# A change to a kernel

A Trainium2 kernel in Tile. Each change is traced through the code before it is run; then its result is given, and at the end why.

## The inputs

From the reference program:

~~~python
D_MODEL = 1024
BATCH = 1
SEQ = 256
DEPTH = 2
N_HEADS = 16
HEAD_DIM = D_MODEL // N_HEADS
MOBA_BLOCK = 256
MOBA_TOPK = 3
Q_CHUNK = 32
ROPE_THETA = 10000.0
RWKV_HEAD = 64
RWKV_HEADS = D_MODEL // RWKV_HEAD
DECAY_LORA = 64
AAA_LORA = 64
GATE_LORA = 128
LNX_EPS = 64e-5
D_FF = ((8 * D_MODEL // 3 + 127) // 128) * 128
CONV_WIDTH = 3
N_MIXERS = 2
N_ATTN_LAYERS = (DEPTH + N_MIXERS - 1) // N_MIXERS
N_RWKV_LAYERS = DEPTH // N_MIXERS
RMS_EPS = 1e-6
kernel_name = 'moba_rwkv7_convffn_hybrid'
_first_inputs = setup_inputs
_narrow_inputs = setup_inputs
~~~

The reference program's inputs, by name, type and shape:

~~~text
x: float32 [1, 256, 1024]
norm_mix: float32 [2, 1024]
norm_ffn: float32 [2, 1024]
norm_final: float32 [1024]
attn_w_qkv: float32 [1, 1024, 3072]
attn_w_o: float32 [1, 1024, 1024]
rwkv_mu: float32 [1, 6, 1024]
rwkv_w_rkv: float32 [1, 3, 1024, 1024]
rwkv_w0: float32 [1, 1024]
rwkv_w1: float32 [1, 1024, 64]
rwkv_w2: float32 [1, 64, 1024]
rwkv_a0: float32 [1, 1024]
rwkv_a1: float32 [1, 1024, 64]
rwkv_a2: float32 [1, 64, 1024]
rwkv_g1: float32 [1, 1024, 128]
rwkv_g2: float32 [1, 128, 1024]
rwkv_k_k: float32 [1, 1024]
rwkv_k_a: float32 [1, 1024]
rwkv_r_k: float32 [1, 16, 64]
rwkv_lnx_w: float32 [1, 1024]
rwkv_lnx_b: float32 [1, 1024]
rwkv_w_o: float32 [1, 1024, 1024]
ffn_w_gate: float32 [2, 1024, 2816]
ffn_w_up: float32 [2, 1024, 2816]
ffn_conv_w: float32 [2, 3, 2816]
ffn_conv_b: float32 [2, 2816]
ffn_w_down: float32 [2, 2816, 1024]
~~~

## The kernel

This version passes the check below. Parts that the changes do not touch are left out, as marked.

~~~python
import math
from contextlib import ExitStack, nullcontext
from itertools import chain
import concourse.bass as bass
import concourse.tile as tile
from concourse import mybir
F32 = mybir.dt.float32
F32R = mybir.dt.float32r
I32 = mybir.dt.int32
AF = mybir.ActivationFunctionType
OP = mybir.AluOpType
AX = mybir.AxisListType.X
S, D, H, N, FF = 256, 1024, 16, 64, 2816
KT, FT, C = D // 128, FF // 128, 128
NB = 17
RMS_EPS, LNX_EPS = 1e-6, 64e-5
DEC = math.exp(-0.5)
NEG = -1e30
VEC = {}
_o = 0
for _n, _w in (("mix0", 8), ("mix1", 8), ("ffn0", 8), ("ffn1", 8), ("final", 8), ("mu", 48), ("w0", 8), ("a0", 8),
               ("k_k", 8), ("k_a", 8), ("r_k", 8), ("lnx_w", 8), ("lnx_b", 8), ("cw0", 66), ("cw1", 66),
# ... lines 23 to 25 left out
NVEC = _o
CON = {}
# ... lines 28 to 32 left out
NCON = _o
class Ring:
    def __init__(self, tl, n, width):
        self.tl, self.n, self.w, self.i = tl, n, width, 0
    def next(self):
        i = self.i % self.n
        self.i += 1
        return self.tl[:, i * self.w:(i + 1) * self.w]
def weave(gens, *others):
    gens, others, live = list(gens), list(others), []
    while gens or live or others:
        if gens:
            live.append(gens.pop(0))
        for group in (live, others):
            for g in list(group):
                try:
                    next(g)
                except StopIteration:
                    group.remove(g)
class Trunk:
    def __init__(self, ctx, tc, a):
        self.tc, self.nc, self.a = tc, tc.nc, a
        nc = self.nc
        pool = lambda n, b, **k: ctx.enter_context(tc.tile_pool(name=n, bufs=b, **k))
        self.cst = pool("cst", 1)
        self.rawp = pool("rawp", 4)
        self.wp = pool("wp", 4)
        self.bp = pool("bp", NB)
        self.wk = pool("wk", 2)
        self.psum = pool("psum", 4, space=bass.MemoryType.PSUM)
        self.h = self.cst.tile([128, KT, S], F32, name="h")
        self.con = self.cst.tile([128, NCON], F32, name="con")
        self.vec = self.cst.tile([128, NVEC], F32, name="vec")
        self.eps = self.cst.tile([128, 3], F32, name="eps")
        nc.vector.memset(self.eps[:, 0:1], RMS_EPS)
        nc.vector.memset(self.eps[:, 1:2], LNX_EPS)
    def table(self, func, after):
        self.nc.scalar.activation(self.eps[:, 2:3], after[:, 0:1], func, scale=0.0)
    def b(self, shape, dt=F32, name="b"):
        return self.bp.tile(shape, dt, name=name, tag="b")
    def acc(self, shape):
        return self.psum.tile(shape, F32, name="acc", tag="acc")
    def pt(self, shape):
        return self.psum.tile(shape, F32, name="pt", tag="pt", bufs=2)
    def pu(self, shape):
        return self.psum.tile(shape, F32, name="pu", tag="pu", bufs=2)
    def t1(self, name="t1"):
        return self.wk.tile([128, S], F32, name=name, tag="t1", bufs=4)
    def t2(self, name="t2"):
        return self.wk.tile([128, 2, S], F32, name=name, tag="t2", bufs=3)
    def v(self, name, i):
        o = VEC[name] + i
        return self.vec[:, o:o + 1]
    def c(self, name, lo=0, n=128):
        o = CON[name] + lo
        return self.con[:, o:o + n]
    def raw(self):
        return self.rawp.tile([128, 1024], F32, name="raw")
    def pieces(self, dram, n, own=0, after=False, fine=0):
        for i in range(n):
            raw = self.raw()
            t = (self.b if i >= n - own else self.wp.tile)([128, 2, 1024], F32R, name="whl")
            w = 512 if i < fine else 1024
            for o in range(0, 1024, w):
                r = raw[:, o:o + w]
                with self.tc.issue_after(self.dma.ins) if after else nullcontext():
                    self.dma = self.nc.sync.dma_start(r, dram[i // 2][:, i % 2 * 1024 + o:i % 2 * 1024 + o + w])
                self.split_act(t[:, 0, o:o + w], t[:, 1, o:o + w], r)
            yield t[:, 0], t[:, 1]
    def split_act(self, hi, lo, src):
        return self.nc.scalar.copy(hi, src), self.nc.vector.tensor_sub(lo, src, hi.bitcast(F32))
    def mm3(self, out, lh, ll, rh, rl, start, stop):
        mm = self.nc.tensor.matmul
        mm(out, lhsT=lh, rhs=rh, start=start, stop=False, skip_group_check=True)
        mm(out, lhsT=lh, rhs=rl, start=False, stop=False, skip_group_check=True)
        mm(out, lhsT=ll, rhs=rh, start=False, stop=stop, skip_group_check=True)
    def begin(self, gname, split=True, tok=False):
        self.g, self.tok = gname, tok
        self.ss = self.wk.tile([128, S], F32, name="ss")
        self.xhi = self.xlo = None
        if split:
            self.xhi = self.b([128, KT, S], F32R, "xhi")
            self.xlo = self.b([128, KT, S], F32R, "xlo")
        self.hg = self.b([128, KT, S], name="hg") if gname == "final" else None
    def finish(self, kt):
        nc, h = self.nc, self.h[:, kt]
        if self.xhi is not None:
            g = self.v(self.g, kt)
            nc.scalar.activation(self.xhi[:, kt], h, AF.Identity, scale=g)
            nc.vector.scalar_tensor_tensor(self.xlo[:, kt], h, g, self.xhi[:, kt].bitcast(F32),
                                           op0=OP.mult, op1=OP.subtract)
        if kt == 0:
            nc.scalar.activation(self.ss, h, AF.Square)
        elif kt < 7 or self.tok:
            sq = self.t1("sq")
            nc.scalar.activation(sq, h, AF.Square)
            nc.vector.tensor_add(self.ss, self.ss, sq)
        else:
            self.s7 = self.wk.tile([128, S], F32, name="s7", bufs=1)
            nc.scalar.activation(self.s7, h, AF.Square)
        if self.hg is not None:
            nc.scalar.activation(self.hg[:, kt], h, AF.Copy, scale=self.v(self.g, kt))
    def rstd_tok(self):
        nc = self.nc
        ps = self.pt([128, 2])
        part = [self.ss] if self.tok else [self.ss, self.s7]
        for t in range(2):
            for i, z in enumerate(part):
                nc.tensor.matmul(ps[:, t:t + 1], lhsT=z[:, t * 128:t * 128 + 128], rhs=self.c("mean", 0, 1),
                                 start=t == i == 0, stop=i == len(part) - 1, skip_group_check=True)
        r = self.wk.tile([128, 2], F32, name="rtok")
        nc.scalar.activation(r, ps, AF.Sqrt, bias=self.eps[:, 0:1])
        nc.vector.reciprocal(r, r)
        return r
    def rstd(self):
        r = self.rstd_tok()
        ps = self.pt([128, S])
        for t in range(2):
            self.nc.tensor.transpose(ps[:, t * 128:t * 128 + 128], r[:, t:t + 1].to_broadcast([128, 128]),
                                     self.c("ident"))
        return ps
    def out_proj(self, w, gname, split=True):
        nc = self.nc
        ps = []
        late = []
        for kt in range(KT):
            z = yield
# ... lines 160 to 186 left out
        for lo, n in ((0, 1), (1, 1), (2, 2), (4, 2), (6, 2)):
# ... lines 188 to 193 left out
    def attention(self, nxt="ffn0"):
        nc = self.nc
        xhi, xlo = self.xhi, self.xlo
        V = self.b([128, 2, D], name="V")
# ... lines 198 to 204 left out
        def unit(g, t):
# ... lines 206 to 217 left out
            if rt is None:
                rt = self.rstd_tok()
                self.table(AF.Exp, rt)
                cs = self.wk.tile([128, 2, 2, 64], F32, name="cs", bufs=1)
# ... lines 222 to 247 left out
        def soft(j):
# ... lines 249 to 258 left out
            st = self.wk.tile([128, 4, 2, 2], F32, name="st", bufs=4)
# ... lines 260 to 278 left out
            if j == H // 2 - 1:
                self.table(AF.Sqrt, p[:, 1])
        def mix(kt):
            po = self.pu([128, S])
            for e in range(2):
                hd, o = 2 * kt + e, slice(64 * e, 64 * e + 64)
                vv = slice(hd * 64, hd * 64 + 64)
                p = ptb[hd // 5][:, hd % 5]
                nc.tensor.matmul(po[o], lhsT=V[:, 0, vv], rhs=p[:, :256], start=True, stop=False,
                                 skip_group_check=True)
                nc.tensor.matmul(po[o, 128:], lhsT=V[:, 1, vv], rhs=p[:, 256:], start=False, stop=True,
                                 skip_group_check=True)
            self.split_act(oh[:, kt], ol[:, kt], po)
            return oh[:, kt], ol[:, kt]
        units = chain.from_iterable(unit(g, t) for g, t in ((1, 0), (1, 1), (0, 2), (1, 2)))
        for _ in chain(unit(0, 0), unit(0, 1)):
            pass
        z = []
        def early():
            for _ in range(13):
                yield
            for kt in range(4):
                z.append(mix(kt))
                yield
        oh = self.b([128, KT, S], F32R, "oh")
        ol = self.b([128, KT, S], F32R, "ol")
        weave(chain.from_iterable((soft(j), iter(())) for j in range(H // 2)), units, early())
        wo = self.out_proj(self.pieces(self.a["wo0"], KT, own=4), nxt)
        next(wo)
        for kt in range(KT):
            if kt >= 4:
                z.append(mix(kt))
            wo.send(z[kt])
    def ffn(self, l, nxt, split=True, ahead=iter(())):
        nc = self.nc
        xhi, xlo = self.xhi, self.xlo
        rs = self.wk.tile([128, S], F32, name="rs", bufs=1)
        nc.scalar.copy(rs, self.rstd())
        gb = self.b([128, 3, 2, S + 2], name="gb")
        nc.gpsimd.memset(gb[:, :, :, 0:2], 0.0)
        tmp = Ring(self.b([128, 2048], name="ftmp"), 8, 256)
        hh = [(self.b([128, 8, S], F32R, "hh"), self.b([128, 8, S], F32R, "hl")) for _ in range(3)]
        w = self.pieces(self.a[f"wgu{l}"], 2 * FT)
        for f in range(FT):
            ps = self.acc([128, 2, S])
            for u in range(2):
                hi, lo = next(w)
                for kt in range(KT):
                    k = slice(kt * 128, kt * 128 + 128)
                    self.mm3(ps[:, u], hi[:, k], lo[:, k], xhi[:, kt], xlo[:, kt], kt == 0, kt == 7)
            g = gb[:, f % 3]
            nc.vector.tensor_mul(g[:, :, 2:], ps, rs[:, None, :].to_broadcast([128, 2, S]))
            cw = lambda i: self.v(f"cw{l}", f * 3 + i)
            t = tmp.next()
            nc.scalar.activation(t, g[:, 0, 2:], AF.Identity, scale=cw(2), bias=self.v(f"cb{l}", f))
            nc.vector.scalar_tensor_tensor(t, g[:, 0, 1:S + 1], cw(1), t, op0=OP.mult, op1=OP.add)
            nc.vector.scalar_tensor_tensor(t, g[:, 0, 0:S], cw(0), t, op0=OP.mult, op1=OP.add)
            nc.scalar.activation(t, t, AF.Silu)
            nc.vector.tensor_mul(t, t, g[:, 1, 2:])
            self.split_act(hh[f // 8][0][:, f % 8], hh[f // 8][1][:, f % 8], t)
        self.table(AF.Sqrt, t)
        self.begin(nxt, split)
        w = self.pieces(self.a[f"wd{l}"], FT)
        blk = 0
        for fo in range(KT):
            ps = self.acc([128, S])
            for f in range(FT):
                if blk % 8 == 0:
                    hi, lo = next(w)
                    if blk >= 56 and blk % 16 == 8:
                        next(ahead, None)
                k = slice(blk % 8 * 128, blk % 8 * 128 + 128)
                blk += 1
                self.mm3(ps, hi[:, k], lo[:, k], hh[f // 8][0][:, f % 8], hh[f // 8][1][:, f % 8],
                         f == 0, f == FT - 1)
            nc.vector.tensor_add(self.h[:, fo], self.h[:, fo], ps)
            self.finish(fo)
    def keys_ahead(self):
        for w in self.pieces(self.a["wk"], KT, own=KT, after=True):
            self.ahead.append(w)
            yield
    def rwkv(self, nxt="ffn1"):
        nc, a, tc = self.nc, self.a, self.tc
        mm = nc.tensor.matmul
        ident, sel = self.c("ident"), self.c("sel", 0, 2)
        headr = self.wk.tile([128, 128], F32R, name="headr", bufs=1)
        nc.gpsimd.tensor_copy(headr, self.c("head"))
        wk = self.ahead
        l1 = self.b([128, 2, KT, 128], name="l1")
        nc.sync.dma_start(l1[:, 0], a["w1a1"])
        nc.sync.dma_start(l1[:, 1], a["g1"])
        l1m = self.b([128, KT, 128], name="l1m")
        for o, n in ((0, 1), (64, 4)):
            m = self.vec[:, VEC["mu"] + n * 8:VEC["mu"] + n * 8 + 8, None]
            nc.vector.tensor_mul(l1m[:, :, o:o + 64], l1[:, 0, :, o:o + 64], m.to_broadcast([128, KT, 64]))
        omk = self.wk.tile([128, KT], F32, name="omk", bufs=1)
        nc.vector.tensor_scalar(omk, self.vec[:, VEC["k_a"]:VEC["k_a"] + KT], -1.0, 1.0, op0=OP.mult, op1=OP.add)
        rs = self.rstd()
        self.table(AF.Sigmoid, rs)
        xn = self.b([128, KT, S + 1], name="xn")
        nc.gpsimd.memset(xn[:, :, 0:1], 0.0)
        xx = self.b([128, KT, S], name="xx")
        def mix(dst, n, kt):
            return nc.vector.scalar_tensor_tensor(dst, xx[:, kt], self.v("mu", n * 8 + kt), xn[:, kt, 1:],
                                                  op0=OP.mult, op1=OP.add)
        def hilo():
            return self.b([128, KT, S], F32R, "mhi"), self.b([128, KT, S], F32R, "mlo")
        def mix2(x, n, kt):
            t = self.t1("mx")
            return mix(t, n, kt), *self.split_act(x[0][:, kt], x[1][:, kt], t)
        pwa, pg = self.pt([128, S]), self.pu([128, S])
        def lora(kt):
            nc.vector.scalar_tensor_tensor(xn[:, kt, 1:], self.h[:, kt], self.v("mix1", kt), rs,
                                           op0=OP.mult, op1=OP.mult)
            nc.vector.tensor_sub(xx[:, kt], xn[:, kt, :S], xn[:, kt, 1:])
            mm(pwa, lhsT=l1[:, 0, kt], rhs=xn[:, kt, 1:], start=kt == 0, stop=False)
            t = self.t1("mx")
            mix(t, 5, kt)
            mm(pwa, lhsT=l1m[:, kt], rhs=xx[:, kt], start=False, stop=kt == 7)
            mm(pg, lhsT=l1[:, 1, kt], rhs=t, start=kt == 0, stop=kt == 7)
        xk = hilo()
        pk = []
        def key(fo, kts):
            f = slice(fo * 128, fo * 128 + 128)
            for kt in kts:
                self.mm3(pk[fo // 2][:, fo % 2], wk[kt][0][:, f], wk[kt][1][:, f], xk[0][:, kt], xk[1][:, kt],
                         kt == 0 and fo % 2 == 0, kt == 7)
        KK = self.b([128, KT, S], name="KK")
        A = self.b([128, KT, S], name="A")
        cm = self.b([128, KT, 2, C + 1], name="cm")
        nc.gpsimd.memset(cm[:, :, :, 0:1], 0.0)
        KE = self.b([128, KT, S], name="KE")
        E2 = self.b([128, KT, 2, C], name="E2")
        E1, E2f = cm, E2.rearrange("p k c t -> p k (c t)")
        Bh, Kt, Kh = A, KK, KE
        xv = hilo()
        l2 = self.b([128, 2, D], name="l2")
        nc.sync.dma_start(l2[:, 0], a["w2a2"])
        nc.sync.dma_start(l2[:, 1], a["g2"])
        lt = self.wk.tile([128, S], F32, name="lt", bufs=1)
        gt = self.wk.tile([128, S], F32, name="gt", bufs=1)
        mid = self.wk.tile([128, KT, 2], F32, name="mid", bufs=1)
        fac = self.wk.tile([128, KT], F32, name="fac", bufs=1)
        two = [slice(2 * p, 2 * p + 2) for p in range(4)]
        def rates(p):
            pw, pa = self.pt([128, 2, S]), self.pu([128, 2, S])
            for e in range(2):
                f = slice((2 * p + e) * 128, (2 * p + e) * 128 + 128)
                mm(pw[:, e], lhsT=l2[:64, 0, f], rhs=lt[:64], start=True, stop=True)
                mm(pa[:, e], lhsT=l2[64:, 0, f], rhs=lt[64:], start=True, stop=True)
            sg = [self.t1("sg") for _ in range(2)]
            for e in range(2):
                fo = 2 * p + e
                nc.scalar.activation(sg[e], pw[:, e], AF.Sigmoid, bias=self.v("w0", fo))
                nc.scalar.activation(A[:, fo], pa[:, e], AF.Sigmoid, bias=self.v("a0", fo))
            return sg
        def decays(p, sg):
            j = two[p]
            for e in range(2):
                fo = 2 * p + e
                for c in range(2):
                    nc.vector.tensor_tensor_scan(cm[:, fo, c, 1:], self.c("ones"), sg[e][:, c * C:c * C + C], 0.0,
                                                 op0=OP.mult, op1=OP.add)
                nc.scalar.activation(KE[:, fo], A[:, fo], AF.Identity, scale=self.v("k_a", fo),
                                     bias=omk[:, fo:fo + 1])
            nc.vector.tensor_copy(mid[:, j], cm[:, j, :, C // 2])
            nc.vector.tensor_sub(cm[:, j], cm[:, j], mid[:, j, :, None].to_broadcast([128, 2, 2, C + 1]))
            nc.vector.tensor_add(fac[:, j], cm[:, j, 0, C], mid[:, j, 1])
        def powers(p):
            j = two[p]
            nc.scalar.activation(E2[:, j], cm[:, j, :, 1:], AF.Exp, scale=DEC)
            nc.scalar.activation(cm[:, j], cm[:, j], AF.Exp, scale=-DEC)
        def rated(p):
            nc.vector.tensor_mul(A[:, two[p]], A[:, two[p]], E2f[:, two[p]])
        def sums(dst, x):
            for e in range(2):
                for tt in range(2):
                    mm(dst[:, tt, 2 * e:2 * e + 2], lhsT=x[:, e, tt * 128:tt * 128 + 128], rhs=sel,
                       start=True, stop=True, skip_group_check=True)
        def spread(ps, r):
            for e in range(4):
                for tt in range(2):
                    mm(ps[e % 2 * 64:e % 2 * 64 + 64, e // 2, tt * 128:tt * 128 + 128],
                       lhsT=r[:, tt, e:e + 1].to_broadcast([128, 64]), rhs=ident, start=True, stop=True,
                       skip_group_check=True)
        sqs, rns = {}, {}
        def square_keys(p):
            nc.scalar.copy(KK[:, two[p]], pk[p])
            sqs[p] = self.t2("sq")
            for e in range(2):
                fo = 2 * p + e
                nc.scalar.activation(sqs[p][:, e], KK[:, fo], AF.Square, scale=self.v("k_k", fo))
        def key_norms(p):
            pn = self.pt([128, 2, 4])
            sums(pn, sqs[p])
            rns[p] = self.wk.tile([128, 2, 4], F32, name="rn")
            nc.scalar.activation(rns[p], pn, AF.Sqrt)
        def rates_of_keys(p):
            nc.vector.tensor_mul(KE[:, two[p]], KE[:, two[p]], KK[:, two[p]])
        def inverse_norms(p):
            nc.vector.tensor_scalar(rns[p], rns[p], 1e-12, None, op0=OP.max)
            nc.vector.reciprocal(rns[p], rns[p])
        def directions(p):
            j = two[p]
            ps = self.pu([128, 2, S])
            spread(ps, rns[p])
            for e in range(2):
                fo = 2 * p + e
                nc.vector.scalar_tensor_tensor(KK[:, fo], KK[:, fo], self.v("k_k", fo), ps[:, e],
                                               op0=OP.mult, op1=OP.mult)
            nc.vector.tensor_mul(A[:, j], A[:, j], KK[:, j])
            kk = KK[:, j].rearrange("p k (c t) -> p k c t", c=2)
            nc.vector.tensor_mul(kk, kk, E1[:, j, :, :C])
        def prod(dst, mask, x, y, q, new):
            ps = [n([128, 4, 128]) for n in new]
            for i in range(4):
                j, t = 2 * q + i // 2, slice(i % 2 * C, i % 2 * C + C)
                for e in range(2):
                    o = slice(64 * e, 64 * e + 64)
                    mm(ps[e][:, i], lhsT=x[o, j, t], rhs=y[o, j, t], start=True, stop=True)
            for e in range(2):
                if mask is None:
                    nc.scalar.copy(dst[e], ps[e])
                else:
                    m = self.c(mask).bitcast(I32)[:, None, :].to_broadcast([128, 4, 128])
                    nc.vector.copy_predicated(dst[e], m, ps[e])
        def at(k, c):
            return k // 4 * 8 + k % 2 * 4 + k // 2 % 2 * 2 + c
        def four(x, q):
            return [x[q // 2][:, i:i + 4] for i in (q % 2 * 8, q % 2 * 8 + 4)]
        def square(zero=True):
            t = [self.b([128, 16, 128], name="sqr") for _ in range(2)]
            if zero:
                for z in t:
                    nc.gpsimd.memset(z, 0.0)
            return t
        TT = square(False)
        VB = self.b([128, 2, D], name="VB")
        vps = {}
        def values(i):
            w, kp = i // 4, i % 4
            if kp == 0:
                vps[w] = [self.acc([128, 512]) for _ in range(2)]
            hi, lo = wvs[i]
            for k2 in range(2):
                kt = 2 * kp + k2
                f = slice(k2 * 512, k2 * 512 + 512)
                for tt in range(2):
                    x = slice(tt * 128, tt * 128 + 128)
                    self.mm3(vps[w][tt], xv[0][:, kt, x], xv[1][:, kt, x], hi[:, f], lo[:, f], kt == 0, kt == 7)
            if kp == 3:
                for tt in range(2):
                    nc.scalar.copy(VB[:, tt, w * 512:w * 512 + 512], vps[w][tt])
        def half(kt):
            if kt == 0:
                pk.extend(self.acc([128, 2, S]) for _ in range(4))
            for fo in range(KT):
                key(fo, (kt,))
        wv, wvs = self.pieces(a["wv"], KT), []
        rest = range(4, KT)
        def order():
            for kt in range(7):
                lora(kt)
            mix2(xk, 2, 0)
            lora(7)
            half(0)
            nc.scalar.activation(lt[:64], pwa[:64], AF.Tanh)
            nc.scalar.copy(lt[64:], pwa[64:])
            nc.scalar.activation(gt, pg, AF.Sigmoid)
            mix2(xk, 2, 1)
            s0 = rates(0)
            half(1)
            mix2(xk, 2, 2)
            decays(0, s0)
            s1 = rates(1)
            half(2)
            mix2(xk, 2, 3)
            decays(1, s1)
            s2 = rates(2)
            half(3)
            mix2(xk, 2, 4)
            mix2(xk, 2, 5)
            mix2(xk, 2, 6)
            mix2(xk, 2, 7)
            decays(2, s2)
            s3 = rates(3)
            decays(3, s3)
            self.table(AF.Exp, A[:, 7])
            for p in range(4):
                powers(p)
            nc.scalar.activation(fac, fac, AF.Exp, scale=-DEC)
            self.table(AF.Sqrt, fac)
            for kt in range(4):
                mix2(xv, 3, kt)
            wvs.append(next(wv))
            for p in range(4):
                rated(p)
            key(0, rest)
            key(1, rest)
            square_keys(0)
            key(2, rest)
            mix2(xv, 3, 4)
            rates_of_keys(0)
            key_norms(0)
            mix2(xv, 3, 5)
            inverse_norms(0)
            key(3, rest)
            square_keys(1)
            directions(0)
            key(4, rest)
            rates_of_keys(1)
            key_norms(1)
            mix2(xv, 3, 6)
            inverse_norms(1)
            prod(four(TT, 0), None, Bh, Kt, 0, (self.pt, self.pu))
            key(5, rest)
            square_keys(2)
            directions(1)
            key(6, rest)
            rates_of_keys(2)
            key_norms(2)
            mix2(xv, 3, 7)
            inverse_norms(2)
            prod(four(TT, 1), None, Bh, Kt, 1, (self.pt, self.pu))
            key(7, rest)
            square_keys(3)
            directions(2)
            wvs.append(next(wv))
            values(0)
            rates_of_keys(3)
            key_norms(3)
            inverse_norms(3)
            prod(four(TT, 2), None, Bh, Kt, 2, (self.pt, self.pu))
            directions(3)
            wvs.append(next(wv))
            values(1)
            wvs.append(next(wv))
            prod(four(TT, 3), None, Bh, Kt, 3, (self.pt, self.pu))
        with tc.manual_schedule(engines={mybir.EngineType.PE, mybir.EngineType.DVE, mybir.EngineType.Activation}):
            order()
        G = self.b([128, KT, S], name="G")
        for p in range(4):
            ps = self.pu([128, 2, S])
            for e in range(2):
                fo = 2 * p + e
                mm(ps[:, e], lhsT=l2[:, 1, fo * 128:fo * 128 + 128], rhs=gt, start=True, stop=True)
            nc.scalar.copy(G[:, 2 * p:2 * p + 2], ps)
        for i in range(2, KT):
            if i > 3:
                wvs.append(next(wv))
            values(i)
        xr = self.b([128, KT, S], name="xr")
        for kt in range(KT):
            mix(xr[:, kt], 0, kt)
        GX = self.b([128, 2, 32, 32], name="GX")
        tm = self.wp.tile([128, 2, 1024], F32, name="whl")[:, 0]
        X = GX[:, 1]
        nc.gpsimd.memset(X, 0.0)
        nc.gpsimd.memset(X.rearrange("p a b -> p (a b)")[:, 0:1024:33], 1.0)
        tg = tm.rearrange("p (a b) -> p a b", b=32)
        for q in range(4):
            r = slice(32 * q, 32 * q + 32)
            nc.scalar.copy(tg[r, :, :16], TT[0][r, :, r].rearrange("p h t -> p t h"))
            nc.vector.tensor_copy(tg[r, :, 16:], TT[1][r, :, r].rearrange("p h t -> p t h"))
        nc.vector.transpose(GX[:, 0], tg)
        for j in range(31):
            n, m = 31 - j, j + 1
            t = tm[:, :n * m].rearrange("p (a b) -> p a b", b=m)
            nc.vector.tensor_mul(t, GX[:, 0, j + 1:, j:j + 1].to_broadcast([128, n, m]),
                                 X[:, j:j + 1, :m].to_broadcast([128, n, m]))
            last = nc.vector.tensor_sub(X[:, j + 1:, :m], X[:, j + 1:, :m], t)
        Rt = self.b([128, KT, 2, C], name="Rt")
        Rtf = Rt.rearrange("p k c t -> p k (c t)")
        nc.gpsimd.memset(Rt[:, :, :, 0:1], 0.0)
        def state():
            PN = self.b([128, 32, 64], name="PN")
            nc.gpsimd.memset(PN, 0.0)
            DT = square()
            for r, o in ((slice(0, 96), 0), (slice(32, 64), 32)):
# ... lines 658 to 660 left out
            for q in range(4):
                r = slice(32 * q, 32 * q + 32)
                nc.scalar.copy(DT[0][r, :, r].rearrange("p h t -> p t h"), td[r, :, :16])
                nc.vector.tensor_copy(DT[1][r, :, r].rearrange("p h t -> p t h"), td[r, :, 16:])
            def corner32(i):
                z = self.pt([128, 16, 32])
                zs = self.t2("zs").rearrange("p a (b c) -> p (a b) c", c=32)
                for hc in range(16):
                    for b0 in (0, 64):
                        r0, r1 = slice(b0, b0 + 32), slice(b0 + 32, b0 + 64)
                        mm(z[r1, hc], lhsT=TT[i][r0, hc, r1], rhs=PN[r0, 16 * i + hc, :32], start=True, stop=True,
                           skip_group_check=True)
                for b0 in (0, 64):
                    r1 = slice(b0 + 32, b0 + 64)
                    nc.scalar.copy(zs[r1], z[r1])
                yield
                q = self.pu([128, 16, 32])
                for hc in range(16):
                    for b0 in (0, 64):
# ... lines 680 to 688 left out
            def corner64(g):
                i, g8 = g // 2, g % 2 * 8
                z = self.pt([128, 8, 64])
                zs = self.t2("zs").rearrange("p a (b c) -> p (a b) c", c=64)
                for k in range(8):
# ... lines 694 to 703 left out
            V = self.b([128, 2, D], name="V")
            for tt in range(2):
                for w in range(2):
                    f = slice(w * 512, w * 512 + 512)
                    v = VB[:, tt, f].rearrange("p (h v) -> p h v", v=64)
                    m = self.wk.tile([128, 8], F32, name="vm")
# ... lines 710 to 718 left out
            XS = self.b([128, 2, D], name="XS")
            def mv(q):
                m = [mt.next().rearrange("p (a b) -> p a b", a=4) for _ in range(2)]
                prod(m, "lt", Kh, Kt, q, (self.pt, self.pu))
                yield
                ps = self.pt([128, 2, 4, 64])
                for k in range(4):
                    hs = slice((4 * q + k) * 64, (4 * q + k) * 64 + 64)
                    for c in range(2):
                        mm(ps[:, c, k], lhsT=m[k % 2][:, k // 2 * 2 + c], rhs=V[:, c, hs], start=True, stop=True)
                nc.scalar.copy(XS[:, :, 256 * q:256 * q + 256], ps.rearrange("p c e v -> p c (e v)"))
            weave(mv(q) for q in range(4))
            BK = self.b([128, 2, D], name="BK")
# ... lines 732 to 737 left out
            U = XS
            S1 = self.wk.tile([128, 8, 64], F32, name="S1", bufs=1)
            def solve(c, q):
                ps = self.pt([128, 8, 64])
                for k in range(8):
                    hd = 8 * q + k
                    mm(ps[:, k], lhsT=DT[q][:, at(k, c)], rhs=XS[:, c, hd * 64:hd * 64 + 64], start=True, stop=True)
                nc.scalar.mul(U[:, c, q * 512:q * 512 + 512], ps.rearrange("p a b -> p (a b)"), -1.0)
# ... lines 746 to 778 left out
            RK = square()
            for q in range(4):
                prod(four(RK, q), "le", Kh, Rtf, q, (self.acc, self.acc))
            VT = self.b([128, KT, S], name="VT")
            bon = VT
            for p in range(4):
                j = slice(2 * p, 2 * p + 2)
                ps = self.acc([128, 2, S])
                for e in range(2):
                    fo = 2 * p + e
                    for tt in range(2):
                        nc.tensor.transpose(ps[:, e, tt * 128:tt * 128 + 128], VB[:, tt, fo * 128:fo * 128 + 128], ident)
                nc.scalar.copy(VT[:, j], ps)
                t = self.t2("rk")
                for e in range(2):
# ... lines 794 to 796 left out
                th, tl = (self.wk.tile([128, 2, S], F32R, name=n, tag="t2", bufs=3) for n in ("rkh", "rkl"))
                self.split_act(th, tl, t)
                ps = self.acc([128, 2, S])
                mm(ps, lhsT=headr, rhs=th, start=True, stop=False)
                mm(ps, lhsT=headr, rhs=tl, start=False, stop=True)
                nc.vector.tensor_mul(bon[:, j], VT[:, j], ps)
                for fo in (2 * p, 2 * p + 1):
# ... lines 804 to 806 left out
            RB = square()
            for q in range(4):
                prod(four(RB, q), "le", Bh, Rtf, q, (self.acc, self.acc))
            py = [self.acc([128, 2, S]) for _ in range(4)]
            def outs(b):
                for jj in range(2):
                    for c in range(2):
                        for e in range(2):
                            j = 2 * b + jj
                            hd = 2 * j + e
                            yield (j, c, slice(64 * e, 64 * e + 64), slice(hd * 64, hd * 64 + 64), at(hd % 8, c),
                                   py[b][64 * e:64 * e + 64, jj, c * C:c * C + C], jj == c == 0)
            for b in range(4):
                for j, c, o, hs, i, y, first in outs(b):
                    mm(y, lhsT=V[:, c, hs], rhs=RK[b // 2][:, i], start=first, stop=False, skip_group_check=True)
            for b in range(4):
                for j, c, o, hs, i, y, first in outs(b):
                    if c:
                        mm(y, lhsT=S1[o, j], rhs=Rtf[o, j, C:], start=False, stop=False, skip_group_check=True)
            wo = self.out_proj(self.pieces(a["wo1"], KT, own=4), nxt)
            next(wo)
            YC = self.b([128, KT, S], name="YC")
            zh, zl = self.b([128, KT, S], F32R, "zh"), self.b([128, KT, S], F32R, "zl")
            def norm(b):
                for j, c, o, hs, i, y, _ in outs(b):
                    mm(y, lhsT=U[:, c, hs], rhs=RB[b // 2][:, i], start=False, stop=True, skip_group_check=True)
                j = slice(2 * b, 2 * b + 2)
                y = YC[:, j]
                sq = self.t2("sq")
                nc.scalar.activation(sq, py[b], AF.Square)
                nc.scalar.copy(y, py[b])
                yield
                pv = self.pt([128, 2, 4])
                sums(pv, sq)
                rn = self.wk.tile([128, 2, 4], F32, name="rn4")
                nc.scalar.activation(rn, pv, AF.Sqrt, scale=1.0 / N, bias=self.eps[:, 1:2])
                nc.vector.reciprocal(rn, rn)
                yield
                ps = self.pu([128, 2, S])
                spread(ps, rn)
                nc.vector.tensor_mul(y, y, ps)
                nc.vector.tensor_mul(y, y, G[:, j])
                nc.vector.tensor_add(y, y, bon[:, j])
                self.split_act(zh[:, j], zl[:, j], y)
            weave(norm(b) for b in range(4))
            for j in range(8):
                wo.send((zh[:, j], zl[:, j]))
        with tc.issue_after(last.ins):
            state()
    def final(self):
        nc = self.nc
        rs = self.rstd()
        for lo, n in ((0, 2), (2, 2), (4, 2), (6, 1), (7, 1)):
            o = self.hg[:, lo:lo + n]
            nc.vector.tensor_mul(o, o, rs[:, None, :].to_broadcast([128, n, S]))
            nc.sync.dma_start(self.a["out"][:, lo:lo + n], o)
def trunk(tc, a):
    with ExitStack() as ctx:
        t = Trunk(ctx, tc, a)
        t.start()
        t.attention()
        t.ahead = []
        t.ffn(0, "mix1", split=False, ahead=t.keys_ahead())
        t.rwkv()
        t.ffn(1, "final", split=False)
        t.final()
def pack(x, norm_mix, norm_ffn, norm_final, attn_w_qkv, attn_w_o, rwkv_mu, rwkv_w_rkv, rwkv_w0, rwkv_w1, rwkv_w2,
# ... lines 874 to 876 left out
    A = np.asarray
    ca = lambda z: np.ascontiguousarray(z)
    col = lambda z: A(z).reshape(-1, 128).T
    kp = lambda w: A(w).reshape(-1, 128, A(w).shape[-1]).transpose(1, 0, 2)
    out = {"x": ca(A(x)[0].T.reshape(KT, 128, S).transpose(1, 0, 2))}
    def stationary(w):
        n = A(w).shape[1] // 128
        return A(w).reshape(-1, 128, n, 128).transpose(2, 1, 0, 3)
    def stream(w):
        t = stationary(w)
        return ca(t.reshape(-1, 2, 128, 1024).transpose(0, 2, 1, 3).reshape(-1, 128, 2048))
    def moving(w):
        n = A(w).shape[1] // 512
        return ca(A(w).reshape(2, 4, 128, n, 512).transpose(3, 0, 2, 1, 4).reshape(2 * n, 128, 2048))
    wq = moving(A(attn_w_qkv)[0]).reshape(3, 2, 2, 128, 2048)
    out["wqkv"] = ca(np.stack([wq[t, g] for t, g in ((0, 0), (1, 0), (0, 1), (1, 1), (2, 0), (2, 1))])
# ... lines 893 to 895 left out
    rkv = A(rwkv_w_rkv)[0]
    out["wr"], out["wk"], out["wv"] = stream(rkv[0]), rows(rkv[1]), moving(rkv[2])
    for l in range(2):
        gu = np.stack([stationary(A(ffn_w_gate)[l]), stationary(A(ffn_w_up)[l])], 2)
        out[f"wgu{l}"] = ca(gu.reshape(FT, 128, 2048))
        d = stationary(A(ffn_w_down)[l]).transpose(1, 0, 2, 3).reshape(128, FT // 2, 2048)
        out[f"wd{l}"] = ca(d.transpose(1, 0, 2))
    out["w1a1"] = ca(np.concatenate([kp(A(rwkv_w1)[0]), kp(A(rwkv_a1)[0])], 2))
    out["g1"] = ca(kp(A(rwkv_g1)[0]))
    out["w2a2"] = ca(np.concatenate([A(rwkv_w2)[0], A(rwkv_a2)[0]], 0))
    out["g2"] = ca(A(rwkv_g2)[0])
# ... lines 907 to 913 left out
    i = np.arange(128)
    head = (i[:, None] // 64 == i[None] // 64).astype(f)
    ident = np.eye(128, dtype=f)
    sel = (i[:, None] // 64 == np.arange(2)[None]).astype(f)
# ... lines 918 to 926 left out
def kernel(**inputs):
# ... lines 928 to 932 left out
    a = {n: nc.dram_tensor(n, z.shape, mybir.dt.from_np(z.dtype), kind="ExternalInput").ap()
         for n, z in arrays.items()}
    a["out"] = nc.dram_tensor("out", (128, KT, S), F32, kind="ExternalOutput").ap()
# ... lines 936 to 941 left out
~~~

## The check

Each version is built for the chip and then run in the instruction-level simulator with its race detector on. The run must end, and the outputs must be finite and agree with the reference within bounds. A version can fail by a data race, a semaphore race, a deadlock, NaN or inf, wrong values, a read of memory that it has not written, or a refusal by the build. The simulator fills memory that was never written with NaN and refuses most reads of bytes that still belong to an earlier tile. Tile gives a tile its slot at its first write; tiles of one tag take their slots in the order in which the code first writes them, while other ready work may be reordered; a deadlock over slots is found when the kernel is built. The race detector takes semaphore waits and drains, with what follows from them, as order. Queue order serves between TensorE's matmuls and transposes, except in the row-tile case below; on another engine it does not order a compute instruction's write after an earlier compute instruction's read, whatever the distance. It also counts as data races, when nothing orders them, two engines on one PSUM bank and 32-partition quadrant, reads included; two matmuls from different row tiles of one tiling mode into one bank and quadrant; and two Pool instructions in which different Q7 cores both read or both write the same 16 partitions, the cores being counted from each operand's start partition. A wait on an engine's compute instruction covers its earlier compute instructions. Most reads of SBUF or PSUM bytes last written under another tensor's name are refused, padding included.

## Change 1, to the kernel above

~~~diff
--- before.py
+++ after.py
@@ -77,7 +77,7 @@
     def pu(self, shape):
         return self.psum.tile(shape, F32, name="pu", tag="pu", bufs=2)
     def t1(self, name="t1"):
-        return self.wk.tile([128, S], F32, name=name, tag="t1", bufs=4)
+        return self.wk.tile([128, S], F32, name=name, tag="t1", bufs=6)
     def t2(self, name="t2"):
         return self.wk.tile([128, 2, S], F32, name=name, tag="t2", bufs=3)
     def v(self, name, i):
@@ -88,10 +88,10 @@
         return self.con[:, o:o + n]
     def raw(self):
         return self.rawp.tile([128, 1024], F32, name="raw")
-    def pieces(self, dram, n, own=0, after=False, fine=0):
+    def pieces(self, dram, n, own=0, lead=0, after=False, fine=0):
         for i in range(n):
             raw = self.raw()
-            t = (self.b if i >= n - own else self.wp.tile)([128, 2, 1024], F32R, name="whl")
+            t = (self.b if i >= n - own or i < lead else self.wp.tile)([128, 2, 1024], F32R, name="whl")
             w = 512 if i < fine else 1024
             for o in range(0, 1024, w):
                 r = raw[:, o:o + w]
@@ -345,7 +345,7 @@
             for f in range(FT):
                 if blk % 8 == 0:
                     hi, lo = next(w)
-                    if blk >= 56 and blk % 16 == 8:
+                    if blk % 16 == 8 and blk >= 16:
                         next(ahead, None)
                 k = slice(blk % 8 * 128, blk % 8 * 128 + 128)
                 blk += 1
@@ -354,8 +354,12 @@
             nc.vector.tensor_add(self.h[:, fo], self.h[:, fo], ps)
             self.finish(fo)
     def keys_ahead(self):
+        self.wvs, self.wv = [], self.pieces(self.a["wv"], KT, lead=2, after=True)
         for w in self.pieces(self.a["wk"], KT, own=KT, after=True):
             self.ahead.append(w)
+            yield
+        for _ in range(2):
+            self.wvs.append(next(self.wv))
             yield
     def rwkv(self, nxt="ffn1"):
         nc, a, tc = self.nc, self.a, self.tc
@@ -406,7 +410,6 @@
         KK = self.b([128, KT, S], name="KK")
         A = self.b([128, KT, S], name="A")
         cm = self.b([128, KT, 2, C + 1], name="cm")
-        nc.gpsimd.memset(cm[:, :, :, 0:1], 0.0)
         KE = self.b([128, KT, S], name="KE")
         E2 = self.b([128, KT, 2, C], name="E2")
         E1, E2f = cm, E2.rearrange("p k c t -> p k (c t)")
@@ -515,18 +518,19 @@
         TT = square(False)
         VB = self.b([128, 2, D], name="VB")
         vps = {}
-        def values(i):
+        def values(i, h):
             w, kp = i // 4, i % 4
-            if kp == 0:
+            if kp == 0 and h == 0:
                 vps[w] = [self.acc([128, 512]) for _ in range(2)]
+            while len(wvs) <= i:
+                wvs.append(next(wv))
             hi, lo = wvs[i]
-            for k2 in range(2):
-                kt = 2 * kp + k2
-                f = slice(k2 * 512, k2 * 512 + 512)
-                for tt in range(2):
-                    x = slice(tt * 128, tt * 128 + 128)
-                    self.mm3(vps[w][tt], xv[0][:, kt, x], xv[1][:, kt, x], hi[:, f], lo[:, f], kt == 0, kt == 7)
-            if kp == 3:
+            kt = 2 * kp + h
+            f = slice(h * 512, h * 512 + 512)
+            for tt in range(2):
+                x = slice(tt * 128, tt * 128 + 128)
+                self.mm3(vps[w][tt], xv[0][:, kt, x], xv[1][:, kt, x], hi[:, f], lo[:, f], kt == 0, kt == 7)
+            if kt == 7:
                 for tt in range(2):
                     nc.scalar.copy(VB[:, tt, w * 512:w * 512 + 512], vps[w][tt])
         def half(kt):
@@ -534,88 +538,110 @@
                 pk.extend(self.acc([128, 2, S]) for _ in range(4))
             for fo in range(KT):
                 key(fo, (kt,))
-        wv, wvs = self.pieces(a["wv"], KT), []
+        pend = []
+        def mix_a(x, n, kt):
+            t = self.t1("mx")
+            mix(t, n, kt)
+            nc.scalar.copy(x[0][:, kt], t)
+            pend.append((x, kt, t))
+        def mix_b():
+            x, kt, t = pend.pop(0)
+            nc.vector.tensor_sub(x[1][:, kt], t, x[0][:, kt].bitcast(F32))
+        def mixes(x, n, kts):
+            for kt in kts:
+                mix_a(x, n, kt)
+                while len(pend) > 1:
+                    mix_b()
+        wv, wvs = self.wv, self.wvs
         rest = range(4, KT)
         def order():
             for kt in range(7):
                 lora(kt)
-            mix2(xk, 2, 0)
+                if kt == 5:
+                    mix_a(xk, 2, 0)
+            mix_b()
             lora(7)
-            half(0)
             nc.scalar.activation(lt[:64], pwa[:64], AF.Tanh)
             nc.scalar.copy(lt[64:], pwa[64:])
             nc.scalar.activation(gt, pg, AF.Sigmoid)
-            mix2(xk, 2, 1)
+            half(0)
+            mixes(xk, 2, (1, 2, 3, 4))
+            nc.vector.memset(cm[:, :, :, 0:1], 0.0)
             s0 = rates(0)
+            s1 = rates(1)
             half(1)
-            mix2(xk, 2, 2)
+            mixes(xk, 2, (5,))
             decays(0, s0)
-            s1 = rates(1)
+            mixes(xk, 2, (6,))
+            decays(1, s1)
+            mixes(xk, 2, (7,))
+            mix_b()
+            s2 = rates(2)
+            s3 = rates(3)
             half(2)
-            mix2(xk, 2, 3)
-            decays(1, s1)
-            s2 = rates(2)
             half(3)
-            mix2(xk, 2, 4)
-            mix2(xk, 2, 5)
-            mix2(xk, 2, 6)
-            mix2(xk, 2, 7)
             decays(2, s2)
-            s3 = rates(3)
             decays(3, s3)
             self.table(AF.Exp, A[:, 7])
             for p in range(4):
                 powers(p)
             nc.scalar.activation(fac, fac, AF.Exp, scale=-DEC)
             self.table(AF.Sqrt, fac)
-            for kt in range(4):
-                mix2(xv, 3, kt)
-            wvs.append(next(wv))
-            for p in range(4):
-                rated(p)
             key(0, rest)
             key(1, rest)
             square_keys(0)
+            rated(0)
+            mixes(xv, 3, (0, 1))
+            rates_of_keys(0)
             key(2, rest)
-            mix2(xv, 3, 4)
-            rates_of_keys(0)
-            key_norms(0)
-            mix2(xv, 3, 5)
-            inverse_norms(0)
             key(3, rest)
             square_keys(1)
+            key_norms(0)
+            rated(1)
+            inverse_norms(0)
+            key(4, rest)
             directions(0)
-            key(4, rest)
+            key(5, rest)
+            square_keys(2)
             rates_of_keys(1)
             key_norms(1)
-            mix2(xv, 3, 6)
             inverse_norms(1)
-            prod(four(TT, 0), None, Bh, Kt, 0, (self.pt, self.pu))
-            key(5, rest)
-            square_keys(2)
+            key(6, rest)
+            mixes(xv, 3, (2,))
             directions(1)
-            key(6, rest)
-            rates_of_keys(2)
-            key_norms(2)
-            mix2(xv, 3, 7)
-            inverse_norms(2)
-            prod(four(TT, 1), None, Bh, Kt, 1, (self.pt, self.pu))
             key(7, rest)
             square_keys(3)
+            rates_of_keys(2)
+            rated(2)
+            key_norms(2)
+            inverse_norms(2)
+            mixes(xv, 3, (3,))
+            mix_b()
+            prod(four(TT, 0), None, Bh, Kt, 0, (self.pt, self.pu))
+            values(0, 0)
             directions(2)
-            wvs.append(next(wv))
-            values(0)
             rates_of_keys(3)
+            rated(3)
             key_norms(3)
             inverse_norms(3)
+            mixes(xv, 3, (4,))
+            prod(four(TT, 1), None, Bh, Kt, 1, (self.pt, self.pu))
+            values(0, 1)
+            directions(3)
+            mixes(xv, 3, (5,))
             prod(four(TT, 2), None, Bh, Kt, 2, (self.pt, self.pu))
-            directions(3)
-            wvs.append(next(wv))
-            values(1)
-            wvs.append(next(wv))
+            values(1, 0)
+            mixes(xv, 3, (6, 7))
+            mix_b()
             prod(four(TT, 3), None, Bh, Kt, 3, (self.pt, self.pu))
         with tc.manual_schedule(engines={mybir.EngineType.PE, mybir.EngineType.DVE, mybir.EngineType.Activation}):
             order()
+        gate = self.wk.tile([128, 3], F32, name="gate", bufs=1)
+        ends = (nc.gpsimd.tensor_copy(gate[:, 0:1], KK[:, 6, 0:1]), nc.scalar.copy(gate[:, 1:2], TT[1][:, 0, 0:1]),
+                nc.vector.tensor_copy(gate[:, 2:3], rns[3][:, 0, 0:1]))
+        late = ExitStack()
+        for x in ends:
+            late.enter_context(tc.issue_after(x.ins))
         G = self.b([128, KT, S], name="G")
         for p in range(4):
             ps = self.pu([128, 2, S])
@@ -623,10 +649,8 @@
                 fo = 2 * p + e
                 mm(ps[:, e], lhsT=l2[:, 1, fo * 128:fo * 128 + 128], rhs=gt, start=True, stop=True)
             nc.scalar.copy(G[:, 2 * p:2 * p + 2], ps)
-        for i in range(2, KT):
-            if i > 3:
-                wvs.append(next(wv))
-            values(i)
+        for i in range(3, 2 * KT):
+            values(i // 2, i % 2)
         xr = self.b([128, KT, S], name="xr")
         for kt in range(KT):
             mix(xr[:, kt], 0, kt)
@@ -851,7 +875,7 @@
             weave(norm(b) for b in range(4))
             for j in range(8):
                 wo.send((zh[:, j], zl[:, j]))
-        with tc.issue_after(last.ins):
+        with late, tc.issue_after(last.ins):
             state()
     def final(self):
         nc = self.nc
~~~

### Trace

1. The hunks, in order.
 - `t1`: tag "t1" goes from 4 to 6 slots of 1 KiB.
 - `pieces`: a new `lead` puts the first pieces in tag "b" (17 slots, `NB = 17`) instead of pool wp.
 - `ffn`: the call to `next(ahead, None)` now starts at blk 24.
 - `keys_ahead`: also creates `self.wv` with `lead=2` and takes two value pieces.
 - `rwkv`: the Pool memset of `cm` column 0 goes, and a Vector memset appears inside `order()`.
 - `values(i, h)`: works on half pieces and fetches on demand.
 - `mix_a`, `mix_b`, `mixes`, `pend`: the split of a mix is delayed by one.
 - `order()`: a new order of rates, decays, keys, `rated`, norms, products and values.
 - `gate`, `ends`, `late`: three small copies, then issue edges to them until the end of `state()`.
 - The values loop after `order()` runs over halves 3 to 15.

2. Calls of `ahead`. blk runs from 0 to 175. The condition `blk % 16 == 8 and blk >= 16` holds at 24, 40, 56, 72, 88, 104, 120, 136, 152 and 168, ten times. The first eight calls yield wk pieces 0 to 7. The ninth leaves the for loop and appends wv piece 0, and the tenth appends wv piece 1. So `self.ahead` has 8 entries and `self.wvs` has 2. `self.wv` exists from the first call. This closes.

3. Tag "b" during the down projection. `xhi`, `xlo`, `gb` and `ftmp` have their last reader in the gate/up part. The six `hh`/`hl` tiles stay, 8 wk pieces and 2 wv pieces arrive: 6 + 8 + 2 = 16 of 17. `begin("mix1", split=False)` takes no "b" tile. This fits.

4. Start of `rwkv`. Once the six hh tiles are read out, 10 slots are held (wk0 to wk7, wv0, wv1). First writes in code order follow: `l1` (DMA), `l1m`, `xn` (memset), `l2` (DMA, before `order()`), `xx` (lora(0)), `xk[0]` (`mix_a(xk, 2, 0)` after lora(5)), `xk[1]` (`mix_b()` before lora(7)). That is 10 + 7 = 17, exactly full. With the `cm` memset in its old place before `l2` it would have been 18; moving it avoids that. This closes.

5. Next first writes. `l1` and `l1m` have their last readers in the lora(7) matmuls, leaving 15. The new `nc.vector.memset(cm...)` gives 16, and `A` in rates(0) gives 17. rates(1) writes the same `A`. `KE` is first written in decays(0), which follows half(0) and half(1) in the code. Those matmuls are the last readers of wk0 and wk1, because `rest = range(4, KT)`. So the count goes to 15, then `KE` makes 16. half(2) and half(3) release wk2 and wk3: 14. They wait for nothing that `KE` must supply; they need `xk` at kt 2 and 3, written earlier. `E2` in powers(0) makes 15.

6. Tag "t1" up to here. After `mixes(xk, 2, (1, 2, 3, 4))` one t is pending; s0 and s1 take four more, then mix_a of kt 5 takes the sixth. The following mix_b releases the kt 4 tile, and decays(0) releases two. With six slots this closes.

7. PSUM. `pwa` and `pg` hold one pt and one pu slot until the Tanh, copy and Sigmoid, placed before rates(0). rates(0) and rates(1) then use two of each, with their Sigmoids in order on the Scalar engine. rates(2) reuses those of rates(0). The four acc slots hold `pk`; square_keys(0) to (3) release them before values(0, 0). No cycle here.

8. The key section. key(0, rest), key(1, rest), then `square_keys(0)` with `nc.scalar.copy(KK[:, two[p]], pk[p])`: first write of `KK`, count 16. `rated(0)` reads E2f for pair 0 only. Then `mixes(xv, 3, (0, 1))`: mix_a for kt 0 writes `x[0]`, so `xv[0]` takes slot 17. mix_a for kt 1 writes the same tile. Then `len(pend)` is 2 and mix_b writes `x[1]`, the first write of `xv[1]`. Is a slot free?

9. The holders at that write, by name: wk4, wk5, wk6, wk7 (4); wv0, wv1 (6); xn, xx (8); l2 (9); xk hi and lo (11); cm (12); A (13); KE (14); E2 (15); KK (16); xv hi (17). `xv[1]` would be the eighteenth. Each holder has a reader later in the code:
 - wk4 to wk7 and xk: key(7, rest).
 - wv0, wv1: values(0, ·) and values(1, ·).
 - xn and xx: the remaining xv mixes and xr.
 - l2: the G matmuls.
 - cm: directions, through E1.
 - A, KK: directions and prod; KE: rates_of_keys and prod.
 - E2: rated(1), (2), (3).
 - xv hi: values.

10. Can one be released first? `order()` stands under `tc.manual_schedule` for PE, DVE and Activation, so those queues keep the written order. E2 needs rated(1) to rated(3), which are Vector instructions behind the blocked mix_b. wk4 to wk7 and xk need key(5) to key(7), which stand behind directions(0) on PE. Its `spread(ps, rns[p])` needs inverse_norms(0), a Vector instruction also behind mix_b. The wv pieces need values, further back still and reading xv lo. Nothing outside these three queues releases a holder: xn and xx have Vector readers inside `order()` behind the blocked mix_b, and the last readers of l2, the G matmuls after `order()`, write `pu` tiles, which take their slots only after those of directions and prod. The wait is circular.

11. Test of the count against the passing code. There the wv pieces came from wp. At the first xv writes the holders were wk4 to wk7, xn, xx, l2, xk (2), cm, A, KE, E2: 13, and xv made 15. All four `rated` calls then came before `square_keys(0)`. KK made 16 and TT[0] made 17. The constant 17 agrees. The change adds two wv tiles beside E2, KK and xv, giving 18.

12. Could the wv pieces take their slots later? Their first writes are `split_act` calls emitted in ffn(0), before `l1` in code order, and tiles of one tag are first written in that order. They hold slots throughout.

13. Remaining places. The new cm memset writes SBUF from Vector, before the decays read column 0, so the bytes have a writer. `gate` is SBUF; its Pool copy reads `KK`, also SBUF, so the Trainium skill's bar on GpSimd touching PSUM is not met. `TT[1]` and `rns[3]` are written before they are read. values covers (0,0), (0,1), (1,0) and then halves 3 to 15, 16 in all, with `start` only at kt 0. The space total cannot be formed, since the widths of con and vec are partly left out; the growth is about 2 KiB.

14. Weighing. The left-out parts of `start`, `unit`, `soft` and `out_proj` do not enter the count, as their tiles are done or come later. The one fault found is the eighteenth "b" tile at the first mix_b of xv, and it holds on every schedule that respects the manual order. The forecast is a deadlock over slots, found when the kernel is built.

Verdict before the run: it deadlocks (chance of passing: 5 in 100).

### Result

The version deadlocked.

~~~text
DeadlockException: Deadlock detected!
Tile raw_4210 (needed by I-4212, InstDMACopy from kernel.py::99) is waiting for a slot of tag 'raw' (without tag= or offset=, a tile's tag is its name) of pool 'rawp' (bufs=4); all of that tag's slots are held by raw_4138, raw_4155, raw_4176, raw_4193.
Tile mlo_3502 (needed by I-3837, InstTensorTensor from kernel.py::549) is waiting for a slot of tag 'b' of pool 'bp' (bufs=17); all of that tag's slots are held by A_3497, E2_3500, KE_3499, KK_3496, cm_3498, l2_3503, mhi_3494, mhi_3501, mlo_3495, whl_3106, whl_3169, whl_3237, whl_3305, whl_3368, whl_3436, xn_3489, xx_3491.
If the tiles on a line above must be live at the same time, raise bufs= for their tag or give some of them another tag.
  line 960, in kernel: with tile.TileContext(nc) as tc:
~~~

## Trying a fix

Steps 9 and 10 hold: `mlo_3502`, xv lo, waits at I-3837 on tag 'b', and the 17 holders are theirs, six `whl` included. The `raw` line follows from that block. One holder must go; `lead=1` suffices even if left-out lines read `E2`, which likely defeats moving `rated`.

~~~diff
--- before.py
+++ after.py
@@ -355,5 +355,5 @@
             self.finish(fo)
     def keys_ahead(self):
-        self.wvs, self.wv = [], self.pieces(self.a["wv"], KT, lead=2, after=True)
+        self.wvs, self.wv = [], self.pieces(self.a["wv"], KT, lead=1, after=True)
         for w in self.pieces(self.a["wk"], KT, own=KT, after=True):
             self.ahead.append(w)
~~~

Both value pieces are still fetched ahead, but the second sits in wp, so xv lo becomes the seventeenth 'b' tile. The key matmuls then free six before TT[0]. In wp the piece keeps one of four slots until values(1, 1), while the down weights need only the rest. The added SBUF for t1 has no closed total, and a fault further on may have been hidden. Both risks look modest. Chance of passing: 82 in 100.

The patched version passed the check.

The run confirms that 17 slots of tag "b" suffice once `lead=1` sends the second value piece to `wp`; the patched version was not run on a chip. The patch cures the fault. It gives up that piece's separate slot and makes it share `wp` with the down weights. Of moving `rated(1)` to `rated(3)` before the `xv` mixes, what the try says of `E2` is a guess at left-out lines.

## Why change 1 failed

The check's statement decides the case: a tile gets its slot at its first write, and it waits until a holder is released. `tc.manual_schedule` fixes the order within each of PE, Vector and Activation, so a last reader behind the waiting write on Vector cannot free a slot for it, nor can one on another queue that waits for such an instruction, as `key(7, rest)` does behind `directions(0)`, which needs `inverse_norms(0)`. Before the change all value pieces came from `wp`, and both halves of `xv` were first written before `KK`.

On a chip. The build stops while the instructions are being ordered, so no program exists and nothing reaches a chip.

The trace in hindsight. Steps 8 to 10 decided the case, and they hold: the first `mix_b` of `xv`, then the test of the holders' later readers against the three fixed queues. Step 2's ten calls (24 to 168) and step 11's 13 holders, 15 with `xv`, recount correctly.

The result settles the doubt of step 12, since two wv pieces are among the held `whl` tiles. The trace does not mention the `raw` wait, which the message lists first. The trace named no second fault, and the patched version showed none.

To carry over. When tiles move into a shared slot tag or the work under a manual schedule is reordered, list the live tiles of that tag at each first write. Where they fill the tag, check that some holder's last readers and writers can all run without that write: none stands behind it on its own queue where that queue's order is fixed, as under `tc.manual_schedule`, and none waits, directly or through other queues, for something that does or for that write.
